# A change to a kernel

A Trainium2 kernel in raw Bass. Each change is traced through the code before it is run; then its result is given, and at the end why.

## The inputs

From the reference program:

~~~python
D_MODEL = 1024
BATCH = 1
SEQ = 128
DEPTH = 1
DEC_BATCH = 1
DEC_SEQ = 256
PAST_LEN = 128
GRID_W = 64
ATTN_HEADS = 8
KV_HEADS = 2
HEAD_DIM = 64
ATTN_WIDTH = ATTN_HEADS * HEAD_DIM
KV_WIDTH = KV_HEADS * HEAD_DIM
ROPE_THETA = 10000.0
Q_BLOCK = 128
GLA_HEADS = 4
GLA_DK = 64
GLA_DV = 128
GLA_K_WIDTH = GLA_HEADS * GLA_DK
GLA_V_WIDTH = GLA_HEADS * GLA_DV
GLA_GATE_RANK = 16
GLA_TAU = 16.0
GLA_CHUNK = 64
N_BRANCHES = 2
IN_WIDTHS = (ATTN_WIDTH, KV_WIDTH, KV_WIDTH, GLA_K_WIDTH, GLA_K_WIDTH, GLA_V_WIDTH, GLA_V_WIDTH,
             2 * GLA_GATE_RANK, N_BRANCHES * D_MODEL)
IN_TOTAL = (ATTN_WIDTH + 2 * KV_WIDTH + 2 * GLA_K_WIDTH + 2 * GLA_V_WIDTH
            + 2 * GLA_GATE_RANK + N_BRANCHES * D_MODEL)
N_GROUPS = 4
EXPERTS_PER_GROUP = 8
N_EXPERTS = N_GROUPS * EXPERTS_PER_GROUP
D_EXPERT = 256
TOP_K_INNER = 2
DEEPNORM_ALPHA = (2.0 * DEPTH) ** 0.25
DEEPNORM_BETA = (8.0 * DEPTH) ** -0.25
LN_EPS = 1e-6
RMS_EPS = 1e-6
~~~

The reference program's inputs, by name, type and shape:

~~~text
x_prompt: float32 [1, 128, 1024]
x_sample: float32 [1, 256, 1024]
cache_k: float32 [1, 1, 128, 2, 64]
cache_v: float32 [1, 1, 128, 2, 64]
state_gla_fwd: float32 [1, 1, 4, 64, 128]
state_gla_bwd: float32 [1, 1, 4, 64, 128]
c: float32 [1, 1024]
c_ctx: float32 [1024]
w_ada: float32 [1, 1024, 6144]
b_ada: float32 [1, 6144]
w_in: float32 [1, 1024, 4384]
q_norm: float32 [1, 64]
k_norm: float32 [1, 64]
gla_w_gate: float32 [1, 2, 16, 256]
gla_b_gate: float32 [1, 2, 256]
gla_norm: float32 [1, 128]
w_br_attn: float32 [1, 512, 1024]
w_br_gla: float32 [1, 512, 1024]
w_out: float32 [1, 1024, 1024]
ln1_g: float32 [1, 1024]
ln1_b: float32 [1, 1024]
router_group_w: float32 [1, 1024, 4]
router_group_b: float32 [1, 4]
router_expert_w: float32 [1, 1024, 32]
router_expert_b: float32 [1, 32]
exp_w_gate: float32 [1, 32, 1024, 256]
exp_w_up: float32 [1, 32, 1024, 256]
exp_w_down: float32 [1, 32, 256, 1024]
ln2_g: float32 [1, 1024]
ln2_b: float32 [1, 1024]
~~~

## The kernel

This version passes the check below. Parts that the changes do not touch are left out, as marked.

~~~python
import numpy as np
from contextlib import ExitStack
import concourse.bass as bass
from concourse import mybir
fp32 = mybir.dt.float32
u32 = mybir.dt.uint32
ALU = mybir.AluOpType
ACT = mybir.ActivationFunctionType
AX = mybir.AxisListType
P = 128
D = 1024
KT = D // P
N_LAT, N_CTX, N_PAST = 256, 128, 128
LAT_TILES, TILES = N_LAT // P, (N_LAT + N_CTX) // P
CTX = TILES - 1
TOKENS = TILES * P
HALF = 512
HEADS, KV, HD = 8, 2, 64
GH, DK, DV = 4, 64, 128
# ... lines 20 to 22 left out
GROUPS, EPG, NE, DE = 4, 8, 32, 256
TOPK = 2
SLOT_ROWS = 64
ROUNDS = TOKENS // SLOT_ROWS
ALPHA = 2.0 ** 0.25
# ... lines 28 to 30 left out
IN_WIDTHS = (HEADS * HD, KV * HD, KV * HD, GH * DK, GH * DK, GH * DV, GH * DV, 2 * RANK, 2 * D)
# ... lines 32 to 34 left out
KVL = 2 * KV * HD + 2 * RANK
CONSTS = dict(ident=P, incl_f=P, incl_b=P, excl_f=P, excl_b=P, before=P, ones=P,
              chunks=2, selcol=2, ropeC=LAT_TILES * HD, ropeS=LAT_TILES * HD,
              iota=NE, iota_rows=P, ids=TOPK * TILES * 2, half=1, mhalf=8)
CAT = {}
_at = 0
for _n, _w in CONSTS.items():
    CAT[_n] = _at
    _at += _w
# ... lines 44 to 49 stand in the diff
        a = np.asarray(a, np.float32).reshape(P, -1)
        c[:, CAT[name]:CAT[name] + a.shape[1]] = a
    s, t = np.arange(P)[:, None], np.arange(P)[None, :]
    same = (s // CHUNK) == (t // CHUNK)
    put("ident", s == t)
    put("incl_f", (same & (s <= t)) / TAU)
    put("incl_b", (same & (s >= t)) / TAU)
    put("excl_f", (same & (s > t)) / TAU)
    put("excl_b", (same & (s < t)) / TAU)
# ... lines 59 to 66 left out
    for i in range(LAT_TILES):
# ... lines 68 to 72 left out
    put("ropeC", np.concatenate(cos, 1))
# ... lines 74 to 76 left out
    ids = np.zeros((P, TOPK, TILES, 2))
    for k in range(TOPK):
        for i in range(TILES):
            ids[:, k, i, 0] = k * TOKENS + i * P + rows + 1
            ids[:, k, i, 1] = i * P + rows + 1
    put("ids", ids)
    put("half", rows // SLOT_ROWS - 2.0)
    put("mhalf", np.full((P, 8), -0.5))
    c[:, NCONST:] = 2 * np.arange(TOKENS)[None] + (rows // SLOT_ROWS)[:, None]
# ... lines 86 to 141 left out
        bank, _, read, k = self.at[job]
# ... lines 143 to 148 left out
        bank, full, _, k = self.at[job]
# ... lines 150 to 182 left out
def program(nc, T):
    ctx = ExitStack()
    with ctx:
# ... lines 186 to 190 left out
        def const(name, a=0, b=None):
            return cst[:, CAT[name] + a:CAT[name] + (CONSTS[name] if b is None else b)]
        ident = const("ident")
# ... lines 194 to 203 left out
        PTr = sb("PTr", [P, 4, HALF])
# ... lines 205 to 209 left out
        rstd = sb("rstd", [P, 8])
# ... lines 211 to 217 left out
        X = sb("X", [P, 24576])
# ... lines 219 to 254 left out
        early = [X[:, 8544:8544 + KT * HALF], X[:, 0:KT * HALF]]
        wout = [X[:, 10240:10240 + KT * HALF], X[:, 14336:14336 + KT * HALF]]
# ... lines 257 to 270 left out
        tail = X[:, 18432:24576].rearrange("p (a s d) -> p a s d", a=3, s=2)
        g1b, sc2b, sh2b = tail[:, 0], tail[:, 1], tail[:, 2]
        ln1 = lambda j: Y1[:, j, 0, :]
        ln2 = ln1
        SLOTW = 3 * KT * DE
        Wflat = W[:, :, :].rearrange("p a b -> p (a b)")
        eslot = [X[:, s * SLOTW:(s + 1) * SLOTW] for s in range(3)] + [Wflat[:, 0:SLOTW]]
        NSLOT = len(eslot)
        OVER = 2
        NY = 2
        KD = KT * DE
        def views(gate, up, down0, down1):
            return ([a.rearrange("p (k n) -> p k n", k=KT) for a in (gate, up)], [down0, down1])
        ebuf = [views(a[:, 0:KD], a[:, KD:2 * KD], a[:, 2 * KD:2 * KD + D], a[:, 2 * KD + D:3 * KD]) for a in eslot]
        PARTED = NSLOT + 1
        ebuf += [views(*(X[:, a:b] for a, b in ((3 * SLOTW, 3 * SLOTW + KD), (3 * SLOTW + KD, 3 * SLOTW + 2 * KD),
                                                (3 * SLOTW + 2 * KD, 3 * SLOTW + 2 * KD + D),
                                                (3 * SLOTW + 2 * KD + D, 4 * SLOTW)))),
                 views(Wflat[:, SLOTW:SLOTW + KD], y2[:, 0:KD], y2[:, KD:KD + D], merged(TILES - 1))]
        NBUF = len(ebuf)
        whole = eslot + [X[:, 3 * SLOTW:4 * SLOTW]]
# ... lines 292 to 294 left out
        xTe = y0[:, NSLOT * HALF:(NSLOT + 2) * HALF].rearrange("p (b k n) -> p b k n", b=2, k=4)
        Yo = PTr[:, 0:NY, :]
        Go, xTo, Yoo = (Wflat[:, j * HALF:(j + 1) * HALF] for j in range(3))
        sgo, hido, hidTo = (Wflat[:, 3 * HALF + j * P:3 * HALF + (j + 1) * P] for j in range(3))
        g2r = PTr[:, 2:4, :]
# ... lines 300 to 309 stand in the diff
        logit = sb("logit", [P, TILES, GROUPS + NE])
        gmask = sb("gmask", [P, TILES, GROUPS])
        gtmp = sb("gtmp", [P, TILES, GROUPS])
        lem = sb("lem", [P, TILES, NE])
        ltmp = sb("ltmp", [P, TILES, NE])
        oh = sb("oh", [P, TOPK, TILES, NE])
        both = sb("both", [P, TILES, NE])
        rv = sb("rv", [P, 8, TILES])
        wk = sb("wk", [P, TOPK, TILES])
        rk = sb("rk", [P, TOPK, TILES])
# ... lines 320 to 322 left out
        idr = wgate2[:, 0:TOPK * TILES * 2 * NE].rearrange("p (j c n) -> p j c n", c=2, n=NE)
# ... lines 324 to 331 left out
        gf = sb("gf", [P, NE])
# ... lines 333 to 339 left out
        h2_d = nc.dram_tensor("h2_rows", [TOKENS * 2, HALF], fp32).ap()
        mod_d = nc.dram_tensor("modulation_rows", [2, 8 * HALF], fp32).ap()
        yp_d = nc.dram_tensor("pair_rows", [TOPK * TOKENS * 2, HALF], fp32).ap()
        banks = [ctx.enter_context(nc.psum_tensor(f"bank{i}", [P, HALF], fp32)) for i in range(8)]
# ... lines 344 to 349 left out
        gub = [banks[5], banks[2]]
        acc = [[banks[0], banks[3]], [banks[4], banks[7]], [banks[5], banks[2]]]
        S = {n: sem(n) for n in (
            "consts_in cond_in params_in states_in zeros_set cond_exp cond_silu x_normed pow_asked "
            "pow_done dve_step small_in kprepped qk_decayed at_masked intra_done gla_full gla_read "
            "negmax_ready q_ready pv_done gout_exp att_normed gated merged_ready mg_sig ln1_in h2_ready "
            "h2_stored exp_asked exp_done ln2_in both_ready rank_ready zeros_g lexp logg_ready "
# ... lines 357 to 363 stand in the diff
        w_in = [sem(f"w_in{j}") for j in range(2)]
        w_free = [sem(f"w_free{j}") for j in range(2)]
        early_in = [sem(f"early_in{j}") for j in range(2)]
        wout_in = [sem(f"wout_in{j}") for j in range(2)]
        b_in = [sem(f"b_in{j}") for j in range(2)]
        ew_in = [sem(f"ew_in{j}") for j in range(len(ebuf))]
        ed_in = [sem(f"ed_in{j}") for j in range(len(ebuf))]
        O = {n: sem(f"over_{n}") for n in (
            "xTe_full xTe_ready gu_full silu_ready hid_ready hT_full hT_ready y_full y_ready gw_step idx_ready "
            "w_in d_in g_in scattered turn gi_set si_set").split()}
        g_in = [sem(f"g_in{j}") for j in range(NSLOT)]
        scattered = [sem(f"scattered{j}") for j in range(NY)]
# ... lines 376 to 380 left out
        def stream(i):
            return 0 if i < LAT_TILES else 1
        block = ctx.enter_context(nc.Block())
        def load_part(eng, name, g, e, s, landed):
            src = T[name][0].rearrange("e (h p c) n -> p e h c n", h=2, p=P)
            eng.dma_start(ebuf[s][0][g].rearrange("p (h c) n -> p h c n", h=2), pick(src, e)).then_inc(landed, 16)
        def load_gate_up(eng, e, s, landed):
            for g, name in enumerate(("exp_w_gate", "exp_w_up")):
                load_part(eng, name, g, e, s, landed)
        def load_down(eng, e, s, landed):
            if s == PARTED:
                for h in range(2):
                    eng.dma_start(ebuf[s][1][h], T["exp_w_down"][0, e, h * P:(h + 1) * P, :]).then_inc(landed, 16)
                return
            both_halves = whole[s][:, 2 * KD:3 * KD].rearrange("p (h n) -> p h n", h=2)
            src = T["exp_w_down"][0].rearrange("e (h p) n -> p e h n", p=P)
            eng.dma_start(both_halves, pick(src, e)).then_inc(landed, 16)
        def down_target(n):
            return (32 if n % NBUF == PARTED else 16) * (n // NBUF + 1)
        def pick(src, e):
            a = src[:, e:e + 1] if isinstance(e, int) else src[:, bass.ds(e, 1)]
            names = "a b c d"[0:2 * (len(a.shape) - 2) - 1]
            return a.rearrange(f"p e {names} -> p (e {names.split()[0]}) {' '.join(names.split()[1:])}")
        SENT = NE - LAST
        def settle(eng):
            eng.sem_inc(S["settled"], 1)
        def overflow(eng, again):
            eng.wait_ge(S["rank_ready"], 1)
            most = eng.value_load(maxu[0:1, 0:1], min_val=0, max_val=TOKENS)
# ... lines 410 to 414 left out
        def _(sp):
            sp.dma_start(cst[:, :], T["consts"][:, 0:NCONST]).then_inc(S["consts_in"], 16)
            def small_loads():
                sp.wait_ge(S["zeros_set"], 3)
                sp.wait_ge(S["zeros_g"], 7)
                for dst, src in ((qnorm, T["q_norm"]), (knorm, T["k_norm"]), (gnorm, T["gla_norm"]),
                                 (zbias, T["gla_b_gate"].rearrange("a j n -> a (j n)"))):
                    sp.dma_start(dst[:, :], src.to_broadcast([P, dst.shape[1]])).then_inc(S["params_in"], 16)
                sp.dma_start(rbias[:, 0:GROUPS], T["router_group_b"].to_broadcast([P, GROUPS])).then_inc(S["params_in"], 16)
                sp.dma_start(rbias[:, GROUPS:GROUPS + NE], T["router_expert_b"].to_broadcast([P, NE]))\
                    .then_inc(S["params_in"], 16)
                sp.dma_start(wrouter[:, :, 0:GROUPS], T["router_group_w"][0].rearrange("(k p) n -> p k n", p=P))\
                    .then_inc(S["params_in"], 16)
                sp.dma_start(wrouter[:, :, GROUPS:GROUPS + NE], T["router_expert_w"][0].rearrange("(k p) n -> p k n", p=P))\
                    .then_inc(S["small_in"], 16)
                for d in range(2):
                    sp.dma_start(wgate2[d * RANK:(d + 1) * RANK, d * GH * DK:(d + 1) * GH * DK], T["gla_w_gate"][0, d])\
                        .then_inc(S["small_in"], 16)
                sp.dma_start(kc, T["cache_k"][0, 0].rearrange("t k d -> t (k d)")).then_inc(S["small_in"], 16)
                sp.dma_start(vc, T["cache_v"][0, 0].rearrange("t k d -> t (k d)")).then_inc(S["small_in"], 16)
                for d, src in enumerate((T["state_gla_fwd"], T["state_gla_bwd"])):
                    for hh in range(2):
                        sp.dma_start(Sl[hh * DK:(hh + 1) * DK, d, :, hh * DV:(hh + 1) * DV],
                                      src[0, 0].rearrange("(a b) d e -> b d a e", b=2)[hh]).then_inc(S["states_in"], 16)
            wi = T["w_in"][0].rearrange("(k p) n -> p k n", p=P)
            wa = T["w_ada"][0].rearrange("(p k) n -> p k n", k=KT)
            for j, (kind, n) in enumerate(WEIGHTS):
# ... lines 442 to 457 left out
                else:
                    w = buf.rearrange("p (m k n) -> p m k n", m=2, k=4)
                    for m, src in enumerate((T["w_br_attn"], T["w_br_gla"])):
                        sp.dma_start(w[:, m], src[0].rearrange("(k p) n -> p k n", p=P)
                                     [:, :, n * HALF:(n + 1) * HALF]).then_inc(w_in[j % 2], 16)
                if kind == "ada" and n == 0:
                    for i in range(TILES):
                        src = T["x_sample"][0, i * P:(i + 1) * P, :] if i < LAT_TILES else T["x_prompt"][0]
# ... lines 466 to 473 left out
            for n in range(2):
                sp.dma_start(wout[n].rearrange("p (k n) -> p k n", k=KT),
                             T["w_out"][0].rearrange("(k p) n -> p k n", p=P)[:, :, n * HALF:(n + 1) * HALF])\
                    .then_inc(wout_in[n], 16)
            load_gate_up(sp, 0, 0, ew_in[0])
            load_down(sp, 0, 0, ed_in[0])
            load_gate_up(sp, 1, 1, ew_in[1])
            sp.wait_ge(w_free[(len(WEIGHTS) - 1) % 2], (len(WEIGHTS) + 1) // 2)
            sp.wait_ge(w_free[len(WEIGHTS) % 2], len(WEIGHTS) // 2)
            load_gate_up(sp, 3, 3, ew_in[3])
            load_down(sp, 3, 3, ed_in[3])
            load_part(sp, "exp_w_gate", 0, PARTED, PARTED, ew_in[PARTED])
            for n in range(2):
                main.wait_full(sp, "wo", n, TILES - 1)
            load_down(sp, 1, 1, ed_in[1])
            load_gate_up(sp, 2, 2, ew_in[2])
            load_down(sp, 2, 2, ed_in[2])
            sp.wait_ge(S["h2_ready"], TILES)
            load_gate_up(sp, 4, 4, ew_in[4])
            load_down(sp, 4, 4, ed_in[4])
# ... lines 494 to 507 stand in the diff
                with sp.Fori(0, NE) as it:
                    sp.wait_ge(O["turn"], (r - 1) * NE + it + 1)
                    settle(sp)
# ... lines 511 to 519 stand in the diff
                    r0 = (k * TOKENS + i * P) * 2
                    sp.dma_start(fin(i, k), yp_d[r0:r0 + 2 * P, :].rearrange("(p h) n -> p (h n)", h=2))\
# ... lines 522 to 530 stand in the diff
                nc.gpsimd.memset(a, 0.0).then_inc(S["zeros_set"], 1)
            for a in (Sl, Sc, kgz, A, kTl, kTc):
                nc.gpsimd.memset(a, 0.0).then_inc(S["zeros_g"], 1)
            nc.gpsimd.memset(zu[:, :], 0).then_inc(S["zeros_g"], 1)
            pool.wait_ge(S["consts_in"], 16)
            asked = [0]
            def power(n):
                asked[0] += 1
                pool.wait_ge(S["pow_asked"], asked[0])
                nc.gpsimd.tensor_tensor(rstd[:, 0:n], ss[:, 0:n], const("mhalf", 0, n), ALU.pow)\
# ... lines 541 to 543 left out
            for kind, a in STEPS:
# ... lines 545 to 557 left out
                elif kind == "chainC" and a == 1:
                    side.wait_read(pool, "uC", 1, 0)
                    side.wait_read(pool, "uC", 1, 1)
                    for d, o in ((0, T["o_sf"]), (1, T["o_sb"])):
                        for hh in range(2):
                            pool.dma_start(o[0, 0].rearrange("(a b) d e -> b d a e", b=2)[hh],
                                           Sc[hh * DK:(hh + 1) * DK, d, :, hh * DV:(hh + 1) * DV])\
                                .then_inc(S["ctx_out"], 16)
                    pool.wait_ge(S["kprepped"], TILES)
                    pool.dma_start(T["o_k"][0, 0].rearrange("t k d -> t (k d)"), kvl[:, CTX, 0:KV * HD])\
                        .then_inc(S["ctx_out"], 16)
                    pool.dma_start(T["o_v"][0, 0].rearrange("t k d -> t (k d)"), kvl[:, CTX, KV * HD:2 * KV * HD])\
# ... lines 570 to 577 left out
            def gather_rows(n):
                pool.indirect_dma_start(G[:, n % NSLOT, :], None, h2_d,
                                        bass.IndirectOffsetOnAxis(ap=gidx[:, n:n + 1], axis=0),
                                        bounds_check=2 * TOKENS - 1, oob_is_err=False).then_inc(g_in[n % NSLOT], 16)
            def scatter_rows(n, landed):
                pool.indirect_dma_start(yp_d, bass.IndirectOffsetOnAxis(ap=sidx[:, n:n + 1], axis=0),
                                        Yo[:, n % NY, :], None,
                                        bounds_check=2 * TOPK * TOKENS - 1, oob_is_err=False)\
                    .then_inc(landed, 16)
            nc.gpsimd.memset(Yo[:, 0:NY, :], 0.0).then_inc(S["zeros_y"], 1)
# ... lines 588 to 590 left out
            pool.wait_ge(S["zeros_y"], 1)
            for n in range(SENT, NE):
                scatter_rows(n, S["cleared"])
            pool.sem_inc(O["turn"], 1)
            def experts(r):
                pool.wait_ge(O["idx_ready"], r)
                settle(pool)
                with pool.Fori(0, NE) as it:
                    done = (r - 1) * NE + it + 1
                    nc.gpsimd.tensor_tensor(gi[:, :], gidxo[:, bass.ds(it, 1)], zu[:, :], ALU.add)\
                        .then_inc(O["gi_set"], 1)
                    nc.gpsimd.tensor_tensor(si[:, :], sidxo[:, bass.ds(it, 1)], zu[:, :], ALU.add)\
                        .then_inc(O["si_set"], 1)
                    pool.wait_ge(O["gi_set"], done)
                    settle(pool)
                    pool.indirect_dma_start(Go, None, h2_d, bass.IndirectOffsetOnAxis(ap=gi[:, 0:1], axis=0),
                                            bounds_check=2 * TOKENS - 1, oob_is_err=False).then_inc(O["g_in"], 16)
                    pool.wait_ge(O["si_set"], done)
                    settle(pool)
                    pool.wait_ge(O["y_ready"], done)
                    settle(pool)
                    pool.indirect_dma_start(yp_d, bass.IndirectOffsetOnAxis(ap=si[:, 0:1], axis=0), Yoo, None,
                                            bounds_check=2 * TOPK * TOKENS - 1, oob_is_err=False)\
                        .then_inc(O["scattered"], 16)
                    pool.wait_ge(O["scattered"], 16 * done)
# ... lines 616 to 618 left out
            for n in range(NSLOT, SENT + NSLOT + 2):
# ... lines 620 to 623 left out
                if m == CHECK:
                    pool.sem_inc(S["round_done"], 1)
                    overflow(pool, experts)
                if m >= 0:
                    pool.wait_ge(S["y_ready"], m + 1)
                    scatter_rows(m, scattered[m % NY])
            for s in range(NY):
# ... lines 631 to 636 stand in the diff
        def _(dve):
            V = nc.vector
            steps = [0]
            told = {}
            def step(ins):
# ... lines 642 to 644 left out
            def tell(ins, name):
                told[name] = told.get(name, 0) + 1
                ins.then_inc(S[name], 1)
                dve.wait_ge(S[name], told[name])
            powers = [0]
            def ask_power(out, in_, scale, shift):
                powers[0] += 1
                V.tensor_scalar(out, in_, scale, shift, ALU.mult, ALU.add).then_inc(S["pow_asked"], 1)
# ... lines 653 to 655 left out
            def norm(src, dst):
# ... lines 657 to 660 left out
                return V.tensor_scalar(dst, src, mv[:, 0:1], rstd[:, 0:1], ALU.subtract, ALU.mult)
            def half_stats(src, g):
                return V.bn_stats(stats[:, g, :], src[:, g * HALF:(g + 1) * HALF])
            def norm_affine(src, dst, gain, shift, have_stats=False):
# ... lines 665 to 669 left out
                step(V.scalar_tensor_tensor(dst, src, mv[:, 0:1], gain, ALU.subtract, ALU.mult))
                dve.wait_ge(S["pow_done"], powers[0])
                return V.scalar_tensor_tensor(dst, dst, rstd[:, 0:1], shift, ALU.mult, ALU.add)
            def per_head(src, h):
                return src.rearrange("p (h d) -> p h d", h=h)
            def rms(src, h, w, scale, shift, gain):
                n = h * w
                step(V.tensor_tensor(t1[:, 0:n], src, src, ALU.mult))
                step(V.tensor_reduce(ss[:, 0:h], per_head(t1[:, 0:n], h), AX.X, ALU.add))
                power(ss[:, 0:h], ss[:, 0:h], scale, shift)
                step(V.tensor_tensor(per_head(src, h), per_head(src, h),
                                     rstd[:, 0:h].unsqueeze(2).to_broadcast([P, h, w]), ALU.mult))
                return V.tensor_tensor(per_head(src, h), per_head(src, h),
                                       gain.unsqueeze(1).to_broadcast([P, h, w]), ALU.mult)
            def rope(src, h, i):
                n, w4 = h * HD, HD // 4
                C = const("ropeC", i * HD, (i + 1) * HD).unsqueeze(1).to_broadcast([P, h, HD])
                sn = const("ropeS", i * HD, (i + 1) * HD).rearrange("p (a b c) -> p a b c", a=2, b=2)
# ... lines 688 to 693 left out
                step(V.tensor_tensor(t1[:, 0:n], t1[:, 0:n], t2[:, 0:n], ALU.add))
            def modulation(n):
# ... lines 696 to 699 left out
                ins = V.tensor_tensor(part[:, n % 4, :], bank[:, :], abias[:, n % 2, :], ALU.add)
# ... lines 701 to 705 left out
            for s in range(2):
                ins = V.tensor_tensor(csil[:, :, s], cond[:, s, :], conde[:, s, :], ALU.mult)
                tell(ins, "cond_silu")
# ... lines 709 to 731 left out
            for kind, a in STEPS:
# ... lines 733 to 784 left out
                elif kind in ("chainL", "chainC"):
# ... lines 786 to 791 left out
                    for d in range(2):
# ... lines 793 to 795 left out
                        for pr in range(PAIRS):
                            for hh in range(2):
                                rows, cols = block_rows(hh), slice(hh * DV, (hh + 1) * DV)
# ... lines 799 to 807 left out
                elif kind == "kT":
                    bank = side.wait_full(dve, "kT", a)
                    for hh in range(2):
                        dst = kTc[block_rows(hh), hh, :] if a == 2 else \
# ... lines 812 to 869 left out
            for i in range(TILES):
                for n in range(2):
                    cols = slice(n * HALF, (n + 1) * HALF)
# ... lines 873 to 930 left out
            def tables(r):
# ... lines 932 to 940 left out
                V.tensor_scalar(tmpi[:, :, :], tabs[:, :, :], 2.0, const("half"), ALU.mult, ALU.add)\
# ... lines 942 to 947 left out
                V.tensor_tensor(rows[:, :], tmpi[:, 1, :], tabs[:, 1, :], ALU.add).then_inc(S["table_step"], 1)
                dve.wait_ge(S["table_step"], 5 * r + 4)
                V.tensor_tensor(back[:, :], tmpi[:, 0, :], tabs[:, 1, :], ALU.add).then_inc(ready, 1)
                V.tensor_scalar(rkj, rkj, -float(SLOT_ROWS), None, ALU.add).then_inc(S["table_step"], 1)
# ... lines 952 to 954 left out
            def row_weights(r):
                lat, ctx = (wl, wc) if isinstance(r, int) else (wlo, wco)
                V.tensor_scalar(ctx[:, :], tmpi[:, 1, :], 2.0 * N_LAT, None, ALU.is_ge).then_inc(S["w_step"], 1)
                dve.wait_ge(S["w_step"], 3 * r + 1)
                V.tensor_tensor(ctx[:, :], ctx[:, :], banks[4][:, 2 * NE:3 * NE], ALU.mult).then_inc(S["w_step"], 1)
                dve.wait_ge(S["w_step"], 3 * r + 2)
                V.tensor_tensor(lat[:, :], banks[4][:, 2 * NE:3 * NE], ctx[:, :], ALU.subtract).then_inc(S["w_step"], 1)
                dve.wait_ge(S["w_step"], 3 * r + 3)
            tables(0)
            step(V.tensor_tensor(gf[:, :], tmpi[:, 1, :], tabs[:, 1, :], ALU.add))
            bank = side.wait_full(dve, "count")
            side.was_read(V.tensor_reduce(cnt[:, 0:1], bank[:, 0:NE], AX.X, ALU.max), "count")
# ... lines 967 to 969 left out
            step(V.tensor_reduce(rv[:, 4, :], gtmp[:, :, :], AX.X, ALU.add))
# ... lines 971 to 974 left out
            tell(V.tensor_tensor(idrw, ohj, wk[:, :, :].rearrange("p k i -> p (k i)").unsqueeze(2)
                                 .to_broadcast([P, TOPK * TILES, NE]), ALU.mult), "weights_asked")
            dve.wait_ge(S["weights_full"], 1)
            row_weights(0)
            def gate_times_up(n):
                dve.wait_ge(S["silu_ready"], n + 1)
                V.tensor_tensor(hid, sg, gub[n % 2][:, P:2 * P], ALU.mult).then_inc(S["hid_ready"], 1)
# ... lines 982 to 984 left out
            def gains(n):
                if n:
                    dve.wait_ge(S["y_ready"], n)
                step(V.tensor_scalar(gw, g2r[:, 0, :], wl[:, n:n + 1], None, ALU.mult))
                step(V.scalar_tensor_tensor(gw, g2r[:, 1, :], wc[:, n:n + 1], gw, ALU.mult, ALU.add))
            def evict(n):
                dve.wait_ge(S["y_full"], n + 1)
                if n < NY:
                    dve.wait_ge(S["cleared"], 16 * LAST)
                else:
                    dve.wait_ge(scattered[n % NY], (n // NY) * 16)
                V.tensor_tensor(Yo[:, n % NY, :], banks[6][:, :], gw, ALU.mult).then_inc(S["y_ready"], 1)
            def experts(r):
                dve.wait_ge(S["y_ready"], CHECK)
                tables(r)
                settle(dve)
                with dve.Fori(0, NE) as it:
# ... lines 1002 to 1007 left out
                    V.scalar_tensor_tensor(gw, g2r[:, 1, :], wnow[:, 1:2], gw, ALU.mult, ALU.add)\
# ... lines 1009 to 1014 left out
                    dve.wait_ge(O["y_full"], n + 1)
                    settle(dve)
                    V.tensor_tensor(Yoo, banks[6][:, :], gw, ALU.mult).then_inc(O["y_ready"], 1)
                    dve.wait_ge(O["y_ready"], n + 1)
                    settle(dve)
            dve.wait_ge(S["gate2_in"], 16 * 4)
            gate_times_up(0)
# ... lines 1022 to 1038 stand in the diff
            dve.wait_ge(S["ln2_in"], 32)
            for i in range(TILES):
                f = fin(i, 0)
                dve.wait_ge(S["acc_full"], i + 1)
                for h in range(2):
                    ins = V.bn_stats(stats[:, h, :], acc[i][h][:, :])
                step(ins)
                step(V.bn_aggr(mv[:, :], stats[:, :, :].rearrange("p a b -> p (a b)")))
                ask_power(ss[:, 0:1], mv[:, 1:2], 1.0, EPS)
                for h in range(2):
                    cols = slice(h * HALF, (h + 1) * HALF)
                    ins = V.scalar_tensor_tensor(f[:, cols], acc[i][h][:, :], mv[:, 0:1], ln2(0)[:, cols],
# ... lines 1051 to 1057 stand in the diff
            act.dma_start(cond[:, 0, :], T["c"][0].rearrange("(p k) -> p k", k=KT)).then_inc(S["cond_in"], 16)
            act.dma_start(cond[:, 1, :], T["c_ctx"].rearrange("(p k) -> p k", k=KT)).then_inc(S["cond_in"], 16)
            act.wait_ge(S["zeros_set"], 3)
            def bias_rows(n):
                act.dma_start(abias[0:2, n % 2, :],
                              T["b_ada"][0:1, n * HALF:(n + 1) * HALF].to_broadcast([2, HALF])).then_inc(b_in[n % 2], 16)
            def ada_block(n):
                act.dma_start(adabuf.rearrange("p (k n) -> p k n", k=KT),
                              T["w_ada"][0].rearrange("(p k) n -> p k n", k=KT)[:, :, n * HALF:(n + 1) * HALF])\
# ... lines 1067 to 1087 left out
            for j, (kind, n, i) in enumerate(PROJ):
                bank = main.wait_full(act, "proj", kind, n, i)
                dst = {"kvl": lambda: kvl[:, i, :], "gqk": lambda: gqk[:, i].rearrange("p a b -> p (a b)"),
                       "vg": lambda: vg[:, i, :], "q": lambda: q[:, i, :], "rg": lambda: rg[:, i, :],
                       "mg": lambda: mgs[:, i, n // 2, (n % 2) * HALF:(n % 2 + 1) * HALF]}[kind]()
                main.was_read(A_(dst, bank[:, 0:dst.shape[1]], ACT.Copy), "proj", kind, n, i)
                for what, a in AFTER[j]:
# ... lines 1095 to 1121 left out
                    elif what == "at":
                        if a:
                            act.wait_ge(S["intra_done"], a)
                        for d in range(2):
                            bank = side.wait_full(act, "at", a, d)
                            b4 = bank[:, :].rearrange("p (h t) -> p h t", h=GH)
                            for c in range(2):
                                rows = slice(c * CHUNK, (c + 1) * CHUNK)
# ... lines 1130 to 1173 left out
            for dst, n in ((g1b, 4), (sc2b, 8), (sh2b, 6)):
                for st in range(2):
                    act.dma_start(dst[:, st, :], mod_d[st:st + 1, (n - 4) * HALF:(n - 2) * HALF].to_broadcast([P, D]))\
# ... lines 1177 to 1182 left out
            for i in range(TILES):
# ... lines 1184 to 1187 left out
                if i == 1:
                    main.wait_full(act, "br", 1, TILES - 1, 1)
                    for t in range(TILES):
                        src = T["x_sample"][0, t * P:(t + 1) * P, :] if t < LAT_TILES else T["x_prompt"][0]
                        act.dma_start(xr(t), src).then_inc(xr_in[t], 16)
                if i < 2:
                    act.dma_start(ln1(i), (T["ln1_g"], T["ln1_b"])[i].to_broadcast([P, D])).then_inc(S["ln1_in"], 16)
# ... lines 1195 to 1200 left out
            for j in range(2):
                act.dma_start(ln2(j), (T["ln2_g"], T["ln2_b"])[j].to_broadcast([P, D])).then_inc(S["ln2_in"], 16)
# ... lines 1203 to 1206 left out
            def tokens(b, done):
                A_(xTe[:, b].rearrange("p k n -> p (k n)"), banks[0][:, :], ACT.Copy).then_inc(done, 1)
            def experts(r):
                with act.Fori(0, NE) as it:
# ... lines 1211 to 1214 left out
                    act.wait_ge(O["gu_full"], n + 1)
# ... lines 1216 to 1219 left out
            for n in range(NE):
                act.wait_ge(S["gu_full"], n + 1)
                if n:
                    act.wait_ge(S["hid_ready"], n)
                A_(sg, gub[n % 2][:, 0:P], ACT.Silu).then_inc(S["silu_ready"], 1)
                if n + 1 < NE:
                    act.wait_ge(S["xTe_full"], n + 2)
# ... lines 1227 to 1232 stand in the diff
            def weights(*w):
                j = WJ[w]
                pe.wait_ge(w_in[j % 2], WCOUNT[w])
                return W[:, j % 2, :]
            def used(ins, *w):
                ins.then_inc(w_free[WJ[w] % 2], 1)
            def modulation(n):
# ... lines 1240 to 1249 left out
                for k in range(KT):
                    j = k % 4
                    ins = mm(bank[32 * j:32 * j + 32, :], csil[:, k, :], w[:, k, :], start=k < 4, stop=k >= 4,
                             skip_group_check=True)
# ... lines 1254 to 1257 left out
            def columns(bank, at, n):
                main.wait_read(pe, "ada", n)
                for j in range(4):
                    ins = mm(bank[:, at + 2 * j:at + 2 * j + 2], part[:, n % 4, j * P:(j + 1) * P], const("selcol"),
# ... lines 1262 to 1270 left out
            def x_transposes(i, g):
# ... lines 1272 to 1274 left out
                for j in range(4):
                    k = 4 * g + j
                    ins = tp(bank[:, j * P:(j + 1) * P], x[:, i, k * P:(k + 1) * P], ident)
# ... lines 1278 to 1284 left out
            def project(kind, n, i):
                w = weights(kind, n)
                cols = KVL if kind == "kvl" else HALF
                w = w[:, 0:KT * cols].rearrange("p (k n) -> p k n", k=KT)
# ... lines 1289 to 1292 left out
                for k in range(KT):
                    ins = mm(bank[:, 0:cols], hT[:, i, k, :], w[:, k, :], start=k == 0, stop=k == KT - 1)
# ... lines 1295 to 1298 left out
            def intra(a):
# ... lines 1300 to 1302 left out
                for d in range(2):
                    for h in range(GH):
                        ins = mm(outb[a][:, h * DV:(h + 1) * DV], A[:, d, h, :], vg[:, a, h * DV:(h + 1) * DV],
                                 start=d == 0 and h == 0, stop=False, skip_group_check=True)
# ... lines 1307 to 1445 left out
            for n in range(2):
                w = weights("br", n).rearrange("p (m k n) -> p m k n", m=2, k=4)
                for i in range(TILES):
# ... lines 1449 to 1451 left out
                    for m, src in enumerate((attnT, glaT)):
# ... lines 1453 to 1455 left out
                        for k in range(4):
                            ins = mm(bank[:, :], src[:, i, k, :], w[:, m, k, :], start=k == 0, stop=k == 3)
# ... lines 1458 to 1460 left out
            for i in range(TILES):
# ... lines 1462 to 1465 left out
                for n in range(2):
# ... lines 1467 to 1469 left out
                    for k in range(KT):
                        ins = mm(bank[:, :], mT[:, i, k, :], w[:, k, :], start=k == 0, stop=k == KT - 1)
# ... lines 1472 to 1476 left out
            for i in range(TILES):
# ... lines 1478 to 1480 left out
                for g in range(2):
                    side.wait_read(pe, "hT", i, g)
                    for k in range(4 * g, 4 * g + 4):
                        ins = mm(bank[:, i * (GROUPS + NE):(i + 1) * (GROUPS + NE)], h2T[:, i, k, :],
                                 wrouter[:, k, :], start=k == 0, stop=k == KT - 1, skip_group_check=True)
# ... lines 1486 to 1489 left out
            mm(bank[:, 0:TILES * NE], const("before"), flat, start=True, stop=True, skip_group_check=True)
            for i in range(1, TILES):
                ins = mm(bank[:, i * NE:TILES * NE], const("ones"), flat[:, 0:(TILES - i) * NE], start=False, stop=True,
                         skip_group_check=True)
            side.filled(ins, "rank")
            bank = side.claim(pe, "count")
            for i in range(TILES):
                ins = mm(bank[:, 0:NE], const("ones"), both[:, i, :], start=i == 0, stop=i == TILES - 1)
# ... lines 1498 to 1501 left out
            def index_tables(r):
                pe.wait_ge(S["onehot_ready"], r + 1)
                for j in range(TOPK * TILES):
                    ins = mm(banks[4][:, 0:2 * NE], Rk[j], idr[:, j].rearrange("p c n -> p (c n)"),
                             start=j == 0, stop=j == TOPK * TILES - 1)
# ... lines 1507 to 1509 left out
            def weight_table():
                for j in range(TOPK * TILES):
                    ins = mm(banks[4][:, 2 * NE:3 * NE], Rk[j], idrw[:, j], start=j == 0, stop=j == TOPK * TILES - 1,
                             skip_group_check=True)
                return ins
            def tokens(rows, done):
                g = rows.rearrange("p (q c) -> p q c", c=4)
# ... lines 1517 to 1522 stand in the diff
                    h, c = k // 4, k % 4
                    if w < len(egu):
                        parts = [(0, 2 * P, lambda hh: egu[w][:, :, k, hh * P:(hh + 1) * P])]
                    else:
                        parts = [(0, P, lambda hh: wg[:, k, hh * P:(hh + 1) * P]),
                                 (P, 2 * P, lambda hh: wu[:, k, hh * P:(hh + 1) * P])]
                    for a, b, rhs in parts:
                        for hh in range(2):
                            ins = mm(bank[hh * 64:hh * 64 + 64, a:b], x_[:, c, h * 64:h * 64 + 64],
                                     rhs(hh), start=k == 0 and a == 0, stop=k == KT - 1,
                                     skip_group_check=True)
                ins.then_inc(done, 1)
            def down(wd, done, hT_=None):
                hT_ = hidT if hT_ is None else hT_
                for hh in range(2):
                    for o in range(2):
                        ins = mm(banks[6][o * 64:o * 64 + 64, :], hT_[:, hh * 64:hh * 64 + 64],
                                 wd[hh][:, o * HALF:(o + 1) * HALF], start=hh == 0, stop=hh == 1,
                                 skip_group_check=True)
                ins.then_inc(done, 1)
            def next_tokens(n):
                pe.wait_ge(g_in[n % NSLOT], (n // NSLOT + 1) * 16)
                if n:
# ... lines 1546 to 1556 stand in the diff
                    pe.wait_ge(S["hT_ready"], n)
                tp(banks[1][:, 0:P], hid, ident).then_inc(S["hT_full"], 1)
            def next_down(n):
                pe.wait_ge(ed_in[n % NBUF], down_target(n))
                pe.wait_ge(S["hT_ready"], n + 1)
                if n:
                    pe.wait_ge(S["y_ready"], n)
                down(ebuf[n % NBUF][1], S["y_full"])
            def residual(i, h):
                mm(acc[i][h][:, :], alphaI, x1(i)[:, h * HALF:(h + 1) * HALF], start=True, stop=False,
# ... lines 1567 to 1573 stand in the diff
                pe.wait_ge(S["hid_ready"], CHECK + 1)
                pe.wait_ge(S["hT_ready"], CHECK)
                pe.wait_ge(S["y_ready"], CHECK)
                index_tables(r)
                settle(pe)
                with pe.Fori(0, NE) as it:
                    done = (r - 1) * NE + it + 1
                    pe.wait_ge(O["g_in"], 16 * done)
                    settle(pe)
                    tokens(Go, O["xTe_full"])
                    pe.wait_ge(O["w_in"], 32 * done)
                    settle(pe)
                    pe.wait_ge(O["xTe_ready"], done)
                    settle(pe)
                    gate_up(banks[5], xTo.rearrange("p (k n) -> p k n", k=4), OVER, O["gu_full"])
                    pe.wait_ge(O["hid_ready"], done)
                    settle(pe)
                    tp(banks[1][:, 0:P], hido, ident).then_inc(O["hT_full"], 1)
                    pe.wait_ge(O["hT_ready"], done)
                    settle(pe)
                    pe.wait_ge(O["d_in"], 16 * done)
                    settle(pe)
                    down(ebuf[OVER][1], O["y_full"], hidTo)
                    pe.wait_ge(O["y_ready"], done)
# ... lines 1598 to 1607 stand in the diff
                if n == CHECK:
                    overflow(pe, experts)
# ... lines 1610 to 1617 stand in the diff
                if n == CHECK:
                    residual(1, 0)
                elif n == CHECK + 1:
                    residual(1, 1)
                elif n == SENT:
# ... lines 1623 to 1643 stand in the diff
                    ins = add_rows(1, i, h)
                ins.then_inc(S["acc_full"], 1)
_INS = ["x_prompt", "x_sample", "cache_k", "cache_v", "state_gla_fwd", "state_gla_bwd", "c", "c_ctx", "w_ada",
        "b_ada", "w_in", "q_norm", "k_norm", "gla_w_gate", "gla_b_gate", "gla_norm", "w_br_attn", "w_br_gla",
        "w_out", "ln1_g", "ln1_b", "router_group_w", "router_group_b", "router_expert_w", "router_expert_b",
        "exp_w_gate", "exp_w_up", "exp_w_down", "ln2_g", "ln2_b"]
_OUTS = [("o_prompt", (1, N_CTX, D)), ("o_sample", (1, N_LAT, D)), ("o_k", (1, 1, N_CTX, KV, HD)),
         ("o_v", (1, 1, N_CTX, KV, HD)), ("o_sf", (1, 1, GH, DK, DV)), ("o_sb", (1, 1, GH, DK, DV))]
def kernel(**inputs):
# ... lines 1653 to 1656 left out
    arrays["consts"] = constants()
# ... lines 1658 to 1663 left out
~~~

## The check

Each version is built for the chip and then run in the instruction-level simulator with its race detector on. The run must end, and the outputs must be finite and agree with the reference within bounds. A version can fail by a data race, a semaphore race, a deadlock, NaN or inf, wrong values, a read of memory that it has not written, or a refusal by the build. The simulator fills memory that was never written with NaN and refuses most reads of bytes that still belong to an earlier tile.

## Change 1, to the kernel above

~~~diff
--- before.py
+++ after.py
@@ -44,6 +44,7 @@
 NCONST = _at
 LAST = 2
 CHECK = 28
+SERIAL = 29
 def constants():
     c = np.zeros((P, NCONST + TOKENS), np.float32)
     def put(name, a):
@@ -300,10 +301,9 @@
         gw = abias[:, 1, :]
         idrw = csil[:, :, :].rearrange("p k n -> p (k n)")[:, 0:TOPK * TILES * NE]\
             .rearrange("p (j n) -> p j n", n=NE)
-        spare = X[:, 2 * SLOTW:3 * SLOTW]
-        tokr = spare[:, 0:TOKENS]
-        sel = spare[:, TOKENS:(1 + LAST) * TOKENS].rearrange("p (e t) -> p e t", e=LAST)
-        alphaI = spare[:, (1 + LAST) * TOKENS:(1 + LAST) * TOKENS + P]
+        tokr = const("incl_f", 0, TOKENS)
+        sel = [const("excl_b", 0, TOKENS), tokr]
+        alphaI = const("ropeC", 0, P)
         sg, hid, hidT = (abias[:, 0, k * P:(k + 1) * P] for k in range(3))
         finb = X[:, 3 * SLOTW:4 * SLOTW].rearrange("p (k i n) -> p k i n", k=TOPK, i=TILES)
         fin = lambda i, k: finb[:, k, i, :]
@@ -357,7 +357,7 @@
             "onehot_ready tables_full idx_ready xTe_full xTe_ready gu_full silu_ready hid_ready hT_full "
             "hT_ready y_full y_ready moe_done ctx_out out_ready out_done table_step z_ready added "
             "settled mod_stored mod_in gate2_in slots_done round_done ada_in weights_asked weights_full "
-            "w_step cleared zeros_y tok_in sel_ready alpha_ready acc_full").split()}
+            "w_step cleared zeros_y tok_in sel_ready alpha_ready acc_full gate_in up_in ctx_added").split()}
         x_in = [sem(f"x_in{i}") for i in range(TILES)]
         xr_in = [sem(f"xr_in{i}") for i in range(TILES)]
         fin_in = [sem(f"fin_in{i}") for i in range(TILES)]
@@ -494,14 +494,22 @@
             sp.wait_ge(S["h2_stored"], 16 * TILES)
             side.wait_full(sp, "hT", TILES - 1, 1)
             load_part(sp, "exp_w_up", 1, PARTED, PARTED, ew_in[PARTED])
-            for n in range(NBUF, NE + 1):
-                if n < NE:
-                    sp.wait_ge(S["gu_full"], n - NBUF + 1)
+            def refill_down(n):
+                if n >= NBUF:
+                    sp.wait_ge(S["y_full"], n - NBUF + 1)
+                load_down(sp, n, n % NBUF, ed_in[n % NBUF])
+            for n in range(NBUF, NE):
+                if n == SERIAL + 1:
+                    refill_down(SERIAL)
+                sp.wait_ge(S["gu_full"], n - NBUF + 1)
+                if n < NE - 1:
                     load_gate_up(sp, n, n % NBUF, ew_in[n % NBUF])
-                m = n - 1
-                if m >= NBUF:
-                    sp.wait_ge(S["y_full"], m - NBUF + 1)
-                load_down(sp, m, m % NBUF, ed_in[m % NBUF])
+                else:
+                    load_part(sp, "exp_w_gate", 0, n, n % NBUF, S["gate_in"])
+                    load_part(sp, "exp_w_up", 1, n, n % NBUF, S["up_in"])
+                if n == NBUF:
+                    sp.dma_start(tokr, T["consts"][:, NCONST:]).then_inc(S["tok_in"], 16)
+                refill_down(n - 1 if n <= SERIAL else n)
             def again(r):
                 sp.wait_ge(S["round_done"], r)
                 settle(sp)
@@ -511,9 +519,6 @@
                     load_gate_up(sp, it, OVER, O["w_in"])
                     load_down(sp, it, OVER, O["d_in"])
             overflow(sp, again)
-            sp.wait_ge(S["slots_done"], 1)
-            sp.wait_ge(S["y_full"], CHECK)
-            sp.dma_start(tokr, T["consts"][:, NCONST:]).then_inc(S["tok_in"], 16)
             sp.wait_ge(S["moe_done"], 1)
             for i in range(TILES):
                 for k in range(TOPK):
@@ -522,9 +527,11 @@
                         .then_inc(fin_in[i], 16)
             for i in range(TILES):
                 sp.wait_ge(S["out_ready"], i + 1)
-                dst = T["o_sample"][0, i * P:(i + 1) * P, :] if i < LAT_TILES else T["o_prompt"][0]
-                sp.dma_start(dst, fin(i, 0)).then_inc(S["out_done"], 16)
-            sp.wait_ge(S["out_done"], 16 * TILES)
+                if i < TILES - 1:
+                    sp.dma_start(T["o_sample"][0, i * P:(i + 1) * P, :], fin(i, 0)).then_inc(S["out_done"], 16)
+                else:
+                    sp.dma_start(T["o_prompt"][0][:, 0:HALF], fin(i, 0)[:, 0:HALF]).then_inc(S["out_done"], 16)
+            sp.wait_ge(S["out_done"], 16 * (TILES + 1))
         @block.gpsimd
         def _(pool):
             for a in (csil[:, :, :], abias[:, :, :], wgate2[0:2 * RANK, :]):
@@ -631,6 +638,8 @@
                 pool.wait_ge(scattered[s], SENT // NY * 16)
             pool.wait_ge(S["cleared"], 16 * LAST)
             pool.sem_inc(S["moe_done"], 1)
+            pool.wait_ge(fin_in[CTX], 32)
+            nc.gpsimd.tensor_tensor(fin(CTX, 0), fin(CTX, 0), fin(CTX, 1), ALU.add).then_inc(S["ctx_added"], 1)
             for i in range(TILES):
                 power(1)
         @block.vector
@@ -1022,17 +1031,19 @@
             for n in range(NE):
                 if n == CHECK:
                     overflow(dve, experts)
-                    V.tensor_scalar(alphaI, ident, ALPHA, None, ALU.mult).then_inc(S["alpha_ready"], 1)
                 hidden(n)
-                if n + 1 < NE:
+                if n < SERIAL and n + 1 < NE:
                     gate_times_up(n + 1)
                 gains(n)
                 evict(n)
-                if n == SENT - 1:
+                if n >= SERIAL and n + 1 < NE:
+                    gate_times_up(n + 1)
+                if n == NBUF:
                     dve.wait_ge(S["tok_in"], 16)
                     for e in range(LAST):
-                        ins = V.tensor_scalar(sel[:, e, :], tokr, gf[:, SENT + e:SENT + e + 1], None, ALU.is_equal)
+                        ins = V.tensor_scalar(sel[e], tokr, gf[:, SENT + e:SENT + e + 1], None, ALU.is_equal)
                     ins.then_inc(S["sel_ready"], 1)
+                    V.tensor_scalar(alphaI, ident, ALPHA, None, ALU.mult).then_inc(S["alpha_ready"], 1)
             for i in range(TILES - 1):
                 dve.wait_ge(fin_in[i], 32)
                 V.tensor_tensor(fin(i, 0), fin(i, 0), fin(i, 1), ALU.add).then_inc(S["added"], 1)
@@ -1051,7 +1062,13 @@
                                                  ALU.subtract, ALU.mult)
                 step(ins)
                 dve.wait_ge(S["pow_done"], powers[0])
-                tell(V.scalar_tensor_tensor(f, f, rstd[:, 0:1], ln2(1), ALU.mult, ALU.add), "out_ready")
+                if i < TILES - 1:
+                    tell(V.scalar_tensor_tensor(f, f, rstd[:, 0:1], ln2(1), ALU.mult, ALU.add), "out_ready")
+                    continue
+                for h in range(2):
+                    cols = slice(h * HALF, (h + 1) * HALF)
+                    V.scalar_tensor_tensor(f[:, cols], f[:, cols], rstd[:, 0:1], ln2(1)[:, cols], ALU.mult, ALU.add)\
+                        .then_inc(S["out_ready"], 1)
         @block.scalar
         def _(act):
             A_ = nc.scalar.activation
@@ -1227,6 +1244,8 @@
                     tokens((n + 1) % 2, S["xTe_ready"])
                 if n == CHECK:
                     overflow(act, experts)
+            act.wait_ge(S["out_ready"], TILES + 1)
+            act.dma_start(T["o_prompt"][0][:, HALF:D], fin(CTX, 0)[:, HALF:D]).then_inc(S["out_done"], 16)
         @block.tensor
         def _(pe):
             mm, tp = nc.tensor.matmul, nc.tensor.transpose
@@ -1517,6 +1536,17 @@
                 for c in range(4):
                     ins = tp(banks[0][:, c * P:(c + 1) * P], g[:, :, c], ident)
                 ins.then_inc(done, 1)
+            def last_gate_up(bank, x_, w, done):
+                wg, wu = ebuf[w][0]
+                for landed, a, b, wx in ((S["gate_in"], 0, P, wg), (S["up_in"], P, 2 * P, wu)):
+                    pe.wait_ge(landed, 16)
+                    for k in range(KT):
+                        h, c = k // 4, k % 4
+                        for hh in range(2):
+                            ins = mm(bank[hh * 64:hh * 64 + 64, a:b], x_[:, c, h * 64:h * 64 + 64],
+                                     wx[:, k, hh * P:(hh + 1) * P], start=k == 0 and a == 0, stop=k == KT - 1,
+                                     skip_group_check=True)
+                ins.then_inc(done, 1)
             def gate_up(bank, x_, w, done):
                 wg, wu = ebuf[w][0]
                 for k in range(KT):
@@ -1546,11 +1576,13 @@
                     pe.wait_ge(S["xTe_ready"], n)
                 tokens(G[:, n % NSLOT, :], S["xTe_full"])
             def next_gate_up(n):
-                pe.wait_ge(ew_in[n % NBUF], (n // NBUF + 1) * 32)
+                if n < NE - 1:
+                    pe.wait_ge(ew_in[n % NBUF], (n // NBUF + 1) * 32)
                 pe.wait_ge(S["xTe_ready"], n + 1)
                 if n >= 2:
                     pe.wait_ge(S["hid_ready"], n - 1)
-                gate_up(gub[n % 2], xTe[:, n % 2], n % NBUF, S["gu_full"])
+                work = gate_up if n < NE - 1 else last_gate_up
+                work(gub[n % 2], xTe[:, n % 2], n % NBUF, S["gu_full"])
             def hidden(n):
                 pe.wait_ge(S["hid_ready"], n + 1)
                 if n:
@@ -1567,7 +1599,7 @@
                    skip_group_check=True)
             def add_rows(e, i, h):
                 half = slice(h * SLOT_ROWS, (h + 1) * SLOT_ROWS)
-                return mm(acc[i][h][:, :], sel[half, e, i * P:(i + 1) * P], Yo[half, (SENT + e) % NY, :],
+                return mm(acc[i][h][:, :], sel[e][half, i * P:(i + 1) * P], Yo[half, (SENT + e) % NY, :],
                           start=False, stop=e == LAST - 1, skip_group_check=True)
             def experts(r):
                 pe.wait_ge(S["xTe_ready"], CHECK + 2)
@@ -1598,10 +1630,10 @@
                     settle(pe)
             index_tables(0)
             next_tokens(0)
+            next_gate_up(0)
+            next_tokens(1)
             pe.wait_ge(S["weights_asked"], 1)
             weight_table().then_inc(S["weights_full"], 1)
-            next_gate_up(0)
-            next_tokens(1)
             side.wait_read(pe, "rank")
             side.wait_read(pe, "count")
             for n in range(NE):
@@ -1610,8 +1642,11 @@
                     pe.nop().then_inc(S["slots_done"], 1)
                     pe.wait_ge(S["alpha_ready"], 1)
                     residual(0, 1)
-                if n + 1 < NE:
+                if n < SERIAL:
                     next_gate_up(n + 1)
+                if n == NE - 1:
+                    for h in range(2):
+                        add_rows(0, 0, h)
                 hidden(n)
                 if n + 2 < NE:
                     next_tokens(n + 2)
@@ -1623,21 +1658,23 @@
                     pe.wait_ge(S["xTe_ready"], NE)
                     residual(0, 0)
                 elif n == SENT + 1:
+                    residual(2, 1)
+                next_down(n)
+                if n >= SERIAL and n + 1 < NE:
+                    next_gate_up(n + 1)
+            for i in range(TILES):
+                if i == TILES - 1:
                     residual(2, 0)
-                next_down(n)
-            residual(2, 1)
-            pe.wait_ge(S["sel_ready"], 1)
-            for i in range(TILES):
-                for h in range(2):
-                    add_rows(0, i, h)
-            for i in range(TILES):
-                pe.wait_ge(fin_in[i], 32)
+                if i:
+                    for h in range(2):
+                        add_rows(0, i, h)
                 if i < TILES - 1:
                     pe.wait_ge(S["added"], i + 1)
+                else:
+                    pe.wait_ge(S["ctx_added"], 1)
                 for h in range(2):
-                    for k in range(1 if i < TILES - 1 else TOPK):
-                        mm(acc[i][h][:, :], ident, fin(i, k)[:, h * HALF:(h + 1) * HALF], start=False, stop=False,
-                           skip_group_check=True)
+                    mm(acc[i][h][:, :], ident, fin(i, 0)[:, h * HALF:(h + 1) * HALF], start=False, stop=False,
+                       skip_group_check=True)
                 if i == 0:
                     pe.wait_ge(S["y_ready"], NE)
                 for h in range(2):
~~~

### Trace

1. Hunks in order.
- Constants: `SERIAL = 29` is added.
- Views: `tokr` becomes cst columns from `incl_f`, `sel` becomes [`excl_b`.., `tokr`], and `alphaI` becomes `ropeC`. All three leave X buffer 2.
- Semaphores: `gate_in`, `up_in` and `ctx_added` are added.
- SP: refills are reordered, expert 31 has its own gate/up loads, `tokr` is loaded at n = 6, and the context output is split.
- Pool: it adds the context `fin` pair.
- DVE: from n = 29 `gate_times_up` follows `evict`, `sel`/`alphaI` are made at n = 6, and the last `out_ready` is split in two.
- ACT: it stores half of the context output.
- PE: `last_gate_up` is new, `weight_table` comes later, gate/up is serial from 29, `add_rows(0, 0, h)` moves into trip 31, other `add_rows` and residuals move, and the `sel_ready` and `fin_in` waits go.

2. Extents in cst. The columns are ident 0, incl_f 128, incl_b 256, excl_f 384, excl_b 512, before 640, ones 768, chunks 896, selcol 898, ropeC 900 and ropeS 1028. `tokr` is 128..512, `sel[0]` is 512..896 and `alphaI` is 900..1028. None overlaps another, or `ident`.

3. Are the old constants still wanted? The load of `tokr` follows `sp.wait_ge(S["gu_full"], n - NBUF + 1)` = 1. That is raised by PE after the printed matmuls with `before` and `ones`, and PE matmuls complete in program order. DVE overwrites `excl_b..ones` after evict(6), which has waited for `y_full` 7. The printed readers close. Other uses of the masks lie in omitted lines.

4. In-place `sel[1]`. With e = 0, DVE reads `tokr` into `sel[0]`. With e = 1 it reads and overwrites `tokr`, and no wait stands between the two. Is that a hazard? It is a same-engine write after read on a strict FIFO queue. The Trainium skill documents stale same-engine read-after-write, and does not say the same of this direction. `gains` does wait for `y_ready` before it rewrites `gw`. This stays open as a lesser doubt.

5. The removed `sel_ready` wait. The order on DVE is sel[0], sel[1], then alphaI with `alpha_ready`. PE runs `pe.wait_ge(S["alpha_ready"], 1)` at n = 28. DVE is FIFO, so that increment covers both `sel` writes. Closed.

6. SP refills, NBUF = 6. Trip 6 loads gate/up 6, tokr, down 5. Trip 29 loads gate/up 29, down 28. Trip 30 loads down 29 (`y_full` 24), gate/up 30 (`gu_full` 25), down 30 (`y_full` 25). Trip 31 waits for `gu_full` 26, loads gate and up with their own semaphores, then down 31 after `y_full` 26. Every down from 5 to 31 is loaded once. Expert 31 uses buffer 1, previously used by 25, whose reads those waits cover. Expert 30 wants `ew_in[0]` = 6·32 = 192 from loads 0, 6, 12, 18, 24 and 30, which agrees.

7. `weight_table` after `next_gate_up(0)`. Gate/up 0 writes banks[5], the tokens write banks[0], and the table writes banks[4] columns 64..96. The old order put `weights_asked`, told after the DVE's read of "count", ahead of the write to banks[5]. Does "count" sit in bank 5? The bank choice of `side` is left out, so this is undecided. No cycle arises: `next_gate_up(0)` needs weights and `xTe_ready` 1, neither of which needs `weights_full`.

8. The serial tail, checked for deadlock.
- PE trip 28: gate/up 29, hidden 28, tokens 30, residual(1,0), down 28.
- PE trip 29: hidden 29, tokens 31, residual(1,1), down 29, gate/up 30 (wants `xTe_ready` 31 and `hid_ready` 29).
- DVE trip 29: hidden 29, gains, evict 29, gate_times_up 30.
- ACT trip 30: waits for `gu_full` 31 and `hid_ready` 30, then makes tokens 31, giving `xTe_ready` 32.
- PE trip 30: hidden 30, wait for `xTe_ready` 32, residual(0,0) in banks[0], down 30, last gate/up 31.

Each wait has its source earlier, so no cycle shows.

9. PE trip 31 begins with `add_rows(0, 0, h)`, before `hidden(31)`. It reads `Yo[half, (SENT + e) % NY, :]`, and (30 + 0) % 2 = 0. The writer of those bytes is evict(30): `V.tensor_tensor(Yo[:, n % NY, :], banks[6][:, :], gw, ALU.mult).then_inc(S["y_ready"], 1)`, which raises `y_ready` to 31. What has PE waited for by then?
- `next_down(30)`: `pe.wait_ge(S["y_ready"], n)` = 30, which is evict(29); `hT_ready` 31; `ed_in[0]`.
- `next_gate_up(31)`: `xTe_ready` 32, and `hid_ready` n − 1 = 30.
- `last_gate_up`: `gate_in` 16 and `up_in` 16.
- `hidden(30)`: `hid_ready` 31.

10. Can one of these imply evict(30) indirectly? evict(30) itself needs `y_full` 31, raised by down(30), the PE work just before the last gate/up. `hid_ready` 31 comes from gate_times_up(30), before evict(30) on DVE. `hT_ready` 31 is asked for by down(30) itself, so it precedes `y_full` 31 and evict(30). `xTe_ready` 32 comes from ACT trip 30, behind `gu_full` 31 and `xTe_full` 32, both before down(30). The loads behind `gate_in` and `up_in` waited only for `gu_full` 26 and older counts. All are satisfied without evict(30). The first waits that would cover it are `hidden(31)`, for `hid_ready` 32 (gate_times_up(31), after evict(30) on DVE), and `next_down(31)`, for `y_ready` 31. Both stand after `add_rows`. Formerly the `add_rows` came after the loop, behind `next_down(31)`.

11. So the DVE write of Yo slot 0 and the PE reads by the two matmuls into banks[0] and banks[3] are unordered. The 32 matmuls of `last_gate_up` may give DVE time, but elapsed time is not an order. If PE wins, the rows of expert 28 are added in place of those of expert 30.

12. Remaining tail. residual(2,1) in banks[2] follows `hidden(31)`, which waits for `hid_ready` 32, so gate_times_up(31) has read the bank. residual(2,0) in banks[5] is later still. Slot 1 is read behind `y_ready` NE. Pool adds the context pair after `fin_in[CTX]` 32, and PE reads it after `ctx_added` 1. DVE writes `fin(2, 0)` only after `acc_full` 3.

13. Output counts. `out_ready` reaches 1, 2, 3, 4; SP's third wait (3) covers the first half and ACT's wait for TILES + 1 = 4 the second. Four stores give `out_done` 64 = 16·(TILES + 1). These close.

14. Ranking. The missing order between evict(30) and `add_rows(0, 0, h)` is present on every schedule and visible in printed lines. The in-place `sel[1]` and the bank of "count" are only possible, and both would also be data races. The forecast is that the race detector reports a data race, most likely on Yo slot 0.

Verdict before the run: it fails with a data race (chance of passing: 6 in 100).

### Result

The version failed with a data race.

~~~text
RaceCondition: Single-core race (core 0)
READ(PTr) without proper synchronization with prior op WRITE(PTr) which is DVE instruction #540, but this READ is only synchronized with DVE instructions through #537.
Prior Instruction I-2095 : DVE TensorTensor wait:S[scattered0]>=240 out=[dt.float32@PTr_set:[[2048, 128], [1, 512]]] in=[dt.float32@bank6_set:[[512, 128], [1, 512]], dt.float32@abias_set+512:[[1024, 128], [1, 512]]] op=AluOpType.mult  update:S[y_ready]++1
Current Instruction I-5331 :  PE Matmult out=[dt.float32@bank0_set:[[512, 128], [1, 512]]] in=[dt.float32@PTr_set:[[2048, 64], [1, 512]], dt.float32@cst_set+512:[[1337, 64], [1, 128]]] start_tensor_calc=False stop_tensor_calc=False tile_size=(64, 128) tile_position=(0, 0) 
~~~

## Trying a fix

Step 9 found this fault. DVE #540 is `evict(30)`, whose wait is `scattered0` ≥ 240. I-5331 is `add_rows(0, 0, 0)`, with `sel[0]` at cst+512 and output in bank0. PE's waits reach only #537, `gate_times_up(30)`. A wait for `y_ready` 31 is missing.

~~~diff
--- before.py
+++ after.py
@@ -1646,4 +1646,5 @@
                     next_gate_up(n + 1)
                 if n == NE - 1:
+                    pe.wait_ge(S["y_ready"], NE - 1)
                     for h in range(2):
                         add_rows(0, 0, h)
~~~

The wait for `y_ready` 31 puts both early matmuls behind `evict(30)`. It cannot deadlock: that eviction needs `y_full` 31 from `down(30)`, already issued, and the scatter of expert 28. The uncounted increment 32 needs `down(31)`, which PE issues after this wait. Slot 1 is already behind `y_ready` NE. The remaining risk is a fault hidden later in the tail, such as the split context output or Pool's addition. Chance of passing: 88 in 100.

The patched version passed the check.

The run confirms that a wait for `y_ready` 31 closes the race; the patched version was not run on a chip. It cures the fault and gives up only the freedom of the two moved matmuls to start before `evict(30)` is done. The naming of #537 as `gate_times_up(30)` above is likely wrong: DVE's `hidden(30)`, with its body left out, stands between `gate_times_up(30)` and `gains(30)`. #537 is therefore likely in `hidden(30)`, raising `hT_ready` 31.

## Why change 1 failed

The rule that decides the case is from the Trainium skill's overview: engines run independently, and only semaphores order them. Before change 1 the call stood after the loop, behind `pe.wait_ge(S["y_ready"], n)` with n = 31 in `next_down(31)`. The move put the read ahead of that wait. A chip may be harmed too, since PE could read expert 28's rows; the failing version was not run on one.

The trace in hindsight. The forecast was right. Steps 9 and 10 decided it and hold: they list the latest PE waits before the moved call and show that none implies evict(30). Step 7 rested on the omitted bank choice of "count". The patched version keeps that order, the in-place `sel[1]` of step 4 and the removed `sel_ready` wait of step 5, so the simulator accepts all three in this run; for a chip the first two are not settled by it.

To carry over. When a consumer is moved from after a loop into its last trip, list the semaphore values its engine has already waited for and compare them with the increment of the exact write being read. A wait on another semaphore serves as well if its increment is on a later compute instruction of the engine whose compute instruction made that write. Here `y_ready` stood at 30, 31 was needed, and no other wait of PE implied it.
